# A change to a kernel

A Trainium2 kernel in Tile. Each change is traced through the code before it is run; then its result is given, and at the end why.

## The inputs

From the reference program:

~~~python
D_MODEL = 1024
BATCH = 1
SEQ = 512
DEPTH = 2
N_EVEN = (DEPTH + 1) // 2
N_ODD = DEPTH // 2
A_CHUNK = 128
A_GROUPS = 4
A_WIDTH = D_MODEL // 2
A_GROUP_DIM = A_WIDTH // A_GROUPS
B_HEADS = 8
B_NOPE = 64
B_ROPE = 32
B_VDIM = 64
B_Q_RANK = 384
B_KV_RANK = 256
B_BLOCK = 128
B_WIDTH = B_HEADS * B_VDIM
ROPE_THETA = 10000.0
EVEN_IN = 2 * A_WIDTH + B_Q_RANK + B_KV_RANK + B_ROPE
C_HEADS = 4
C_DK = D_MODEL // 2 // C_HEADS
C_DV = D_MODEL // C_HEADS
C_GATE_RANK = 16
C_GATE_TAU = 16.0
C_CHUNK = 64
ODD_IN = 2 * C_HEADS * C_DK + 2 * C_HEADS * C_DV + C_GATE_RANK
D_FF = 4 * D_MODEL
ALPHA = (2.0 * DEPTH) ** 0.25
BETA = (8.0 * DEPTH) ** -0.25
LN_EPS = 1e-5
kernel_name = "hybrid_gmlp_mla_gla_deepnorm"
_drawn_inputs = setup_inputs
def setup_inputs(seed: int = 0) -> dict:
    key = jax.random.key(seed)
    ks = jax.random.split(key, 26)
    def nrm(k, shape, scale):
        return jax.random.normal(k, shape, jnp.float32) * scale
    def gain(k, shape):
        return 1.0 + nrm(k, shape, 0.02)
    d = D_MODEL
    return {
        "x": nrm(ks[0], (BATCH, SEQ, d), 1.0),
        "positions": jnp.broadcast_to(jnp.arange(SEQ, dtype=jnp.int32), (BATCH, SEQ)),
        "ln1_g": gain(ks[1], (DEPTH, d)),
        "ln1_b": nrm(ks[2], (DEPTH, d), 0.02),
        "ln2_g": gain(ks[3], (DEPTH, d)),
        "ln2_b": nrm(ks[4], (DEPTH, d), 0.02),
        "w_in_even": nrm(ks[5], (N_EVEN, d, EVEN_IN), d ** -0.5),
        "a_w_s": nrm(ks[6], (N_EVEN, A_GROUPS, A_CHUNK, A_CHUNK), A_CHUNK ** -0.5),
        "a_b_s": 1.0 + nrm(ks[7], (N_EVEN, A_GROUPS, A_CHUNK), 0.1),
        "a_ln_g": gain(ks[8], (N_EVEN, A_GROUPS, A_GROUP_DIM)),
        "a_ln_b": nrm(ks[9], (N_EVEN, A_GROUPS, A_GROUP_DIM), 0.02),
        "b_q_norm": gain(ks[10], (N_EVEN, B_Q_RANK)),
        "b_kv_norm": gain(ks[11], (N_EVEN, B_KV_RANK)),
        "b_w_uq": nrm(ks[12], (N_EVEN, B_Q_RANK, B_HEADS * (B_NOPE + B_ROPE)), B_Q_RANK ** -0.5),
        "b_w_ukv": nrm(ks[13], (N_EVEN, B_KV_RANK, B_HEADS * (B_NOPE + B_VDIM)), B_KV_RANK ** -0.5),
        "w_out_even": nrm(ks[14], (N_EVEN, A_WIDTH + B_WIDTH, d), BETA * (A_WIDTH + B_WIDTH) ** -0.5),
        "w_in_odd": nrm(ks[15], (N_ODD, d, ODD_IN), d ** -0.5),
        "c_w_gate": nrm(ks[16], (N_ODD, C_GATE_RANK, C_HEADS * C_DK), C_GATE_RANK ** -0.5),
        "c_b_gate": nrm(ks[17], (N_ODD, C_HEADS * C_DK), 0.1),
        "c_ln_g": gain(ks[18], (N_ODD, C_DV)),
        "c_ln_b": nrm(ks[19], (N_ODD, C_DV), 0.02),
        "w_out_odd": nrm(ks[20], (N_ODD, C_HEADS * C_DV, d), BETA * (C_HEADS * C_DV) ** -0.5),
        "w_ff1": nrm(ks[21], (DEPTH, d, D_FF), d ** -0.5),
        "w_ff2": nrm(ks[22], (DEPTH, D_FF, d), BETA * D_FF ** -0.5),
    }
def setup_inputs(seed=0):
    import zlib
    import numpy as np
    out = dict(_drawn_inputs(seed))
    spreads = {}
    factors = {'a_b_s': 3.214,
     'a_ln_g': 34.892,
     'a_ln_b': 31.459,
     'b_q_norm': 8.0,
     'b_kv_norm': 8.0,
     'c_b_gate': 6.236,
     'c_ln_g': 26.301,
     'c_ln_b': 25.96}
    for name, (base, spread) in spreads.items():
        noise = np.random.default_rng([zlib.crc32(name.encode()), seed]).standard_normal(out[name].shape)
        drawn = base * np.exp(spread * noise) if base else spread * noise
        out[name] = __import__('jax').numpy.asarray(drawn.astype(out[name].dtype))
    for name, factor in factors.items():
        out[name] = (out[name] * factor).astype(out[name].dtype)
    return out
~~~

## The kernel

This version passes the check below. Parts that the changes do not touch are left out, as marked.

~~~python
import itertools
import math
from collections import deque
from contextlib import ExitStack
import numpy as np
import concourse.bass as bass
import concourse.tile as tile
from concourse import mybir
from concourse._compat import with_exitstack
F32 = mybir.dt.float32
F32R = mybir.dt.float32r
I32 = mybir.dt.int32
U8 = mybir.dt.uint8
AF = mybir.ActivationFunctionType
ALU = mybir.AluOpType
P = 128
D = 1024
S = 512
NT = S // P
KD = D // P
DFF = 4 * D
DEPTH = 2
ALPHA = (2.0 * DEPTH) ** 0.25
LN_EPS = 1e-5
A_WIDTH = 512
A_GROUPS = 4
B_HEADS, B_NOPE, B_ROPE, B_VDIM = 8, 64, 32, 64
B_QK = B_NOPE + B_ROPE
B_Q_RANK, B_KV_RANK = 384, 256
ROPE_THETA = 10000.0
HALF = B_ROPE // 2
C_HEADS, C_DK, C_DV = 4, 128, 256
C_GATE_RANK = 16
C_GATE_TAU = 16.0
WIDE, NARROW = (64, 32, 16), (8, 4, 2, 1)
NEG = -1.0e30
MAGIC_RSQRT = float(0x5F3759DF)
MAGIC_ROUND = 1.5 * 2.0**23
WG = 1024
def two_pi_parts():
    rest, parts = 2.0 * math.pi, []
    for _ in range(3):
        e = math.floor(math.log2(rest))
        q = 2.0 ** (e - 7)
        c = math.floor(rest / q) * q
        parts.append(c)
        rest -= c
    return parts + [float(np.float32(rest))]
class Fill:
    def __init__(self):
        self.q = deque()
        self.owed = 0.0
        self.left = 0.0
    def add(self, gen, w):
        self.q.append(gen)
        self.left += w
        return gen
    def _step(self):
        try:
            c = next(self.q[0])
            self.owed -= c
            self.left -= c
        except StopIteration:
            self.q.popleft()
    def run(self, w):
        self.owed = max(self.owed, -2.0) + w
        while self.q and self.owed > 0.0:
            self._step()
    def until(self, gen, w):
        if gen in self.q:
            while gen in self.q:
                self._step()
            self.owed = 0.0
            self.run(w)
    def drain(self):
        while self.q:
            self._step()
        self.owed = self.left = 0.0
@with_exitstack
def trunk(ctx: ExitStack, tc: tile.TileContext, a: dict, out: bass.AP):
    nc = tc.nc
    ctx.enter_context(tc.manual_schedule(engines={mybir.EngineType.PE}))
    const = ctx.enter_context(tc.tile_pool(name="const", bufs=1))
    wp = ctx.enter_context(tc.tile_pool(name="wp", bufs=8))
    sm = ctx.enter_context(tc.tile_pool(name="sm", bufs=6))
    ps = ctx.enter_context(tc.tile_pool(name="ps", bufs=1, space=bass.MemoryType.PSUM))
    XH = const.tile([P, KD, S], F32R, name="XH")
    XL = const.tile([P, KD, S], F32R, name="XL")
    XN = const.tile([P, NT, D], F32, name="XN")
    LG = const.tile([P, D], F32, name="LG")
    LB = const.tile([P, D], F32, name="LB")
    ident = const.tile([P, P], F32, name="ident")
    EPS = const.tile([P, 1], F32, name="EPS")
    nc.vector.memset(EPS, LN_EPS)
    BANKS = {"mm": 3, "sc": 2, "o": 1, "tp": 2}
    cycle = itertools.cycle(["mm", "sc", "mm", "sc", "mm", "o"])
    def bank(name, tag=None):
        tag = tag or next(cycle)
        return ps.tile([P, 512], F32, tag=tag, name=name, bufs=BANKS[tag])
    def granule(src, kb, cols, pool=wp, raw=None):
        n = kb * cols
        if raw is None:
            raw = wp.tile([P, WG], F32, tag="raw", name="raw", bufs=3)
        hi = pool.tile([P, WG], F32R, tag="whi", name="whi")
        lo = pool.tile([P, WG], F32R, tag="wlo", name="wlo")
        nc.sync.dma_start(raw[:, :n].rearrange("p (k c) -> p k c", k=kb), src.rearrange("(k p) c -> p k c", p=P))
        nc.scalar.copy(hi[:, :n], raw[:, :n])
        nc.vector.tensor_tensor(lo[:, :n], raw[:, :n], hi[:, :n].bitcast(F32), ALU.subtract)
        v = lambda x: x[:, :n].rearrange("p (k c) -> p k c", k=kb)
        return v(hi), v(lo)
    def weave(a, b, n):
        live = True
        while live:
            live = False
            for g, m in ((b, 1), (a, n)):
                for _ in range(m):
                    c = next(g, None)
                    if c is None:
                        break
                    live = True
                    yield c
    def granules(w, r0, rows, kb, cols, pool=wp):
        return [granule(w[r:r + kb * P, cols], kb, cols.stop - cols.start, pool) for r in range(r0, r0 + rows, kb * P)]
    def mm3(acc, lh, ll, rh, rl, first, last):
        nc.tensor.matmul(acc, lh, rh, start=first, stop=False)
        nc.tensor.matmul(acc, lh, rl, start=False, stop=False)
        nc.tensor.matmul(acc, ll, rh, start=False, stop=last)
    def split(hi, lo, src):
        nc.scalar.copy(hi, src)
        nc.vector.tensor_tensor(lo, src, hi.bitcast(F32), ALU.subtract)
    def rsqrt_(var, n, eps=LN_EPS):
        v = sm.tile([P, n], F32, tag=f"nv{n}", name="nv")
        w = sm.tile([P, n], F32, tag=f"nw{n}", name="nw")
        y = sm.tile([P, n], F32, tag=f"ny{n}", name="ny")
        t = sm.tile([P, n], F32, tag=f"nt{n}", name="nt")
        nc.vector.tensor_scalar(v, var, eps, None, ALU.add)
        nc.vector.tensor_scalar(w, var, eps, -0.5, ALU.add, ALU.mult)
        nc.vector.tensor_scalar(y.bitcast(I32), v.bitcast(I32), -0.5, MAGIC_RSQRT, ALU.mult, ALU.add)
        for _ in range(3):
            if n == 1:
                nc.vector.tensor_scalar(t, y, y, w, ALU.mult, ALU.mult)
            else:
                nc.vector.tensor_tensor(t, y, y, ALU.mult)
                nc.vector.tensor_tensor(t, t, w, ALU.mult)
            nc.vector.scalar_tensor_tensor(y, t, 1.5, y, ALU.add, ALU.mult)
        return y
    def tb(t):
        return slice(t * P, (t + 1) * P)
    def to_xT(src, k0, nk, t):
        for k in range(0, nk, 4):
            m = min(4, nk - k)
            pt = bank("xt", "tp")
            for j in range(m):
                nc.tensor.transpose(pt[:, j * P:(j + 1) * P], src[:, (k + j) * P:(k + j + 1) * P], ident)
            split(XH[:, k0 + k:k0 + k + m, tb(t)], XL[:, k0 + k:k0 + k + m, tb(t)],
                  pt[:, :m * P].rearrange("p (k c) -> p k c", k=m))
    def load_ln(g, b):
        nc.sync.dma_start(LG, g.partition_broadcast(P))
        nc.sync.dma_start(LB, b.partition_broadcast(P))
    def new_stats():
        return [sm.tile([P, 2, 6], F32, tag="st", name="st", bufs=8) for _ in range(NT)]
    def add_cols(t, cols, acc, first, stats=()):
        x = XN[:, t, cols]
        nc.vector.scalar_tensor_tensor(x, x, ALPHA if first else 1.0, acc, ALU.mult, ALU.add)
        n = (cols.stop - cols.start) // max(1, len(stats))
        for i, st in enumerate(stats):
            nc.vector.bn_stats(st, x[:, i * n:(i + 1) * n])
    def add_half(t, n, acc, first, stats):
        add_cols(t, slice(n * 512, (n + 1) * 512), acc, first, [stats[t][:, n]] if stats else ())
    def ln_block(t, stats):
        x = XN[:, t, :]
        mv = sm.tile([P, 2], F32, tag="mv", name="mv")
        nc.vector.bn_aggr(mv, stats)
        nc.vector.scalar_tensor_tensor(x, x, mv[:, 0:1], LG, ALU.subtract, ALU.mult)
        rs = rsqrt_(mv[:, 1:2], 1)
        nc.vector.scalar_tensor_tensor(x, x, rs, LB, ALU.mult, ALU.add)
    def ln_store(t, stats):
        x = XN[:, t, :]
        mv = sm.tile([P, 2], F32, tag="mv", name="mv")
        nc.vector.bn_aggr(mv, stats)
        ls = sm.tile([P, 8], F32, tag="mv", name="ls")
# ... lines 182 to 184 left out
        for c in (slice(0, 512), slice(512, D)):
            nc.vector.scalar_tensor_tensor(x[:, c], x[:, c], mv[:, 0:1], LG[:, c], ALU.subtract, ALU.mult)
        nc.vector.reciprocal(y, q)
        nc.vector.tensor_scalar(z, y, y, w, ALU.mult, ALU.mult)
        nc.vector.scalar_tensor_tensor(rs, z, 1.5, y, ALU.add, ALU.mult)
        for c in (slice(0, 512), slice(512, D)):
            nc.vector.scalar_tensor_tensor(x[:, c], x[:, c], rs, LB[:, c], ALU.mult, ALU.add)
            nc.sync.dma_start(out[tb(t), c], x[:, c])
    def norms(mm, stats, bt=None):
        for t in range(NT):
            mm(t, 0, 0, KD)
            yield
            mm(t, 1, 0, 6)
            if t > 0:
                (bt or block_T)(t - 1)
            mm(t, 1, 6, KD)
            ln_block(t, stats[t])
            yield
    def block_T(t):
        to_xT(XN[:, t, :], 0, KD, t)
    def act_stat(acc, lh, ll, g, per, ks, last):
        for k in ks:
            wh, wl = g[k // per]
            mm3(acc, lh[k], ll[k], wh[:, k % per], wl[:, k % per], k == 0, k == last)
    def in_order():
        return tc.manual_schedule(engines={mybir.EngineType.DVE})
    def xblk(t):
        return [XH[:, k, tb(t)] for k in range(KD)], [XL[:, k, tb(t)] for k in range(KD)]
    HALF_S, HK_, GF = S // 2, KD // 2, 2 * P
    PRODUCTS = {"P1": ("A11", "B11"), "P2": ("A12", "B21"), "p3": ("s4", "B22"), "p4": ("A22", "t4"),
                "p5": ("s1", "t1"), "p6": ("s2", "t2"), "p7": ("s3", "t3")}
    ff_T = {}
    def ff(layer, hp, fp, xp, out_proj, prefetch):
        w1, w2 = a["w_ff1"][layer], a["w_ff2"][layer]
        NG = DFF // 2 // GF
# ... lines 220 to 224 left out
        ops["A21"] = ops["s1"]
        def operand(n, t, src, which=(0, 1)):
            h, l = (z[:, :, (t % 2) * P:(t % 2 + 1) * P] for z in ops[n])
            src = src.rearrange("p (k c) -> p k c", k=HK_)
            if 0 in which:
                nc.scalar.copy(h, src)
            if 1 in which:
                nc.vector.tensor_tensor(l, src, h.bitcast(F32), ALU.subtract)
        def x_T(t):
            if t < 2:
                xs = [fp.tile([P, S], F32, tag="x", name="xr", bufs=4) for _ in range(2)]
            else:
                if t == 2:
                    kept.append(xp.tile([P, 2, 2, S], F32, tag="xk", name="xr2"))
                xs = [kept[0][:, t - 2, h] for h in range(2)]
            for h in range(2):
                pt = bank("xt", "tp")
                for j in range(HK_):
                    nc.tensor.transpose(pt[:, tb(j)], XN[:, t, (h * HK_ + j) * P:(h * HK_ + j + 1) * P], ident)
                xr[t, h] = xs[h]
                nc.scalar.copy(xs[h], pt)
                operand(f"A{1 + t // 2}{1 + h}", t, xs[h], (0, 1) if t < 2 else (0,))
        def x_lo(t):
            for h in range(2):
                operand(f"A{1 + t // 2}{1 + h}", t, xr[t, h], (1,))
        def x_sums():
            SUMS = (("s1", (2, 1), (2, 0), (2, 0)), ("s3", (0, 0), (2, 0), (0, 0)), ("s2", (0, 0), (2, 1), (2, 1)),
                    ("s4", (2, 1), (0, 1), (0, 1)))
            at = {}
            for n, x, y, to in (SUMS[1], SUMS[0], *SUMS[2:]):
                for t in range(2):
                    i, j, k = (xr[z[0] + t, z[1]] for z in (x, y, to))
                    at[n, t] = k
                    nc.vector.tensor_tensor(k, i, j, ALU.add if n == "s2" else ALU.subtract)
                if n in ("s1", "s4"):
                    yield
            for n in ("s1", "s3", "s2", "s4"):
                if n != "s1":
                    ops[n] = (xp.tile([P, HK_, HALF_S], F32R, tag=n + "h", name="sh"),
                              xp.tile([P, HK_, HALF_S], F32R, tag=n + "l", name="sl"))
# ... lines 265 to 272 left out
        BLOCK = {"B11": (0, 0), "B12": (0, 1), "B22": (1, 1), "B21": (1, 0)}
        SUM = {"t1": ("B11", "B12"), "t3": ("B12", "B22"), "t2": ("t1", "B22"), "t4": ("t2", "B21")}
        def load1(g, n):
            for m in (n,) if g == 0 else {"B11": ("B11", "B12"), "B21": ("B21",), "t1": ("B22",)}.get(n, ()):
                if g == 0 and m != "B22":
                    raw = wp.tile([P, WG], F32, tag="raw", name="raw", bufs=3)
                elif g == 0 or m in ("B11", "B12"):
                    raw = xp.tile([P, WG], F32, tag="cr", name="cr", bufs=2)
                else:
                    if g not in kept2:
                        kept2[g] = xp.tile([P, 2, WG], F32, tag="xk", name="cr2")
                    raw = kept2[g][:, m == "B21"]
                raws[g, m] = raw
                nc.sync.dma_start(raw.rearrange("p (k c) -> p k c", k=HK_), w1v(*BLOCK[m], g))
        def sum1(g, n):
            if n in SUM and (g, n) not in raws:
                x, y = SUM[n]
                raws[g, n] = raws[g, x]
                nc.vector.tensor_tensor(raws[g, n], raws[g, x], raws[g, y], ALU.add)
        def pair(spare=None):
            if spare is not None:
                return [xp.tile([P, WG], F32R, tag=t, name="ws", **({"bufs": 2} if t == "cr" else {})) for t in spare]
            return wp.tile([P, WG], F32R, tag="whi", name="whi"), wp.tile([P, WG], F32R, tag="wlo", name="wlo")
        EARLY = {"B11": ("s2h", "s2l"), "B21": ("s3h", "s3l"), "B12": ("s4h", "s4l")}
        LAST = [("s4h", "s4l"), ("s3h", "s3l"), ("s2h", "s2l"), ("cr", "cr")]
        def terms1(g, n):
            sum1(g, n)
            raw = raws[g, n]
            if (g, n) == (0, "B22"):
                his = [hp.tile([P, HK_, P], F32R, tag="hh", name="wh") for _ in range(2)]
                los = [hp.tile([P, HK_, P], F32R, tag="hl", name="wl") for _ in range(2)]
# ... lines 304 to 310 left out
        def load2(c, n, half):
            r = half * 2048 + c * GF
            raw = wp.tile([P, WG], F32, tag="raw", name="raw", bufs=3)
            nc.sync.dma_start(raw.rearrange("p (k c) -> p k c", k=2),
                              w2[r:r + GF, n * 512:(n + 1) * 512].rearrange("(k p) c -> p k c", p=P))
            raws["w2", c, n, half] = raw
        def terms2(c, n, half):
            raw = raws.pop(("w2", c, n, half))
            hi, lo = pair(LAST[(c - NG + 2) * 2 + half] if c >= NG - 2 and n == 1 else None)
            split(hi, lo, raw)
            v = lambda x: x.rearrange("p (k c) -> p k c", k=2)
            got_w["w2", c, n, half] = v(hi), v(lo)
        hq = {}
        turns = itertools.cycle("xq")
        def scratch(g):
            return fp.tile([P, S], F32, name="r", **({"tag": "x", "bufs": 4} if g and next(turns) == "x" else {"tag": "q"}))
        def relu2(g, i, j, src, into=None):
            hh = hp.tile([P, 2, HALF_S], F32R, tag="hh", name="hh")
            hl = hp.tile([P, 2, HALF_S], F32R, tag="hl", name="hl")
            r = into if into is not None else scratch(g)
            f = lambda z: z.rearrange("p j t -> p (j t)")
            nc.scalar.activation(r, src, AF.Relu)
            nc.scalar.activation(r, r, AF.Square)
            nc.scalar.copy(f(hh), r)
            late.append(lambda: nc.vector.tensor_tensor(f(hl), r, f(hh).bitcast(F32), ALU.subtract))
            hq[g][i, j] = hh, hl
        late = []
        def flush():
            while late:
                late.pop(0)()
        banks, state = {}, {}
        RELEASED = {"P1": "a", "P2": "a", "p3": "c", "p4": "d", "p5": "e", "p6": "b", "p7": "d"}
        def mul(acc, op, w, first):
            xh, xl = ops[op]
            his, los = w
            for j in range(2):
                d = acc[:, j * HALF_S:(j + 1) * HALF_S]
                for k in range(HK_):
                    for i, (l, r) in enumerate(((his[j][:, k], xh[:, k]), (his[j][:, k], xl[:, k]), (los[j][:, k], xh[:, k]))):
                        nc.tensor.matmul(d, l, r, start=first and j == k == i == 0, stop=j == 1 and k == HK_ - 1 and i == 2,
                                         skip_group_check=True)
        def plain(i, j, k):
            hq.setdefault(0, {})
            if k == 0:
                banks[0, i, j] = bank("f1")
            mul(banks[0, i, j], f"A{i + 1}{k + 1}", got_w[0, f"B{k + 1}{j + 1}"], k == 0)
            if k == 1:
                relu2(0, i, j, banks[0, i, j])
        def product(g, n):
# ... lines 360 to 367 left out
            V = LG[:, g % 2 * 512:(g % 2 + 1) * 512]
            X = LB[:, g % 2 * 512:(g % 2 + 1) * 512]
            bk = lambda z: banks[g, z]
            hq.setdefault(g, {})
            def step(name, needs, fn):
                if name not in done and needs <= done:
                    done.add(name)
                    fn()
            def c22():
                r = scratch(g)
                nc.vector.tensor_tensor(r, X, bk("d"), ALU.subtract)
                relu2(g, 1, 1, r, r)
            def c12():
                nc.vector.tensor_tensor(bk("c"), X, bk("c"), ALU.subtract)
                relu2(g, 0, 1, bk("c"))
            def c21():
                nc.vector.tensor_tensor(bk("d"), bk("d"), V, ALU.subtract)
                relu2(g, 1, 0, bk("d"))
            step("p1s", {"P1"}, lambda: nc.scalar.copy(V, bk("a")))
            step("V", {"p1s", "p6"}, lambda: nc.vector.tensor_tensor(V, bk("b"), V, ALU.subtract))
            step("X", {"V", "p5"}, lambda: nc.vector.tensor_tensor(X, V, bk("e"), ALU.subtract))
            step("C11", {"P2"}, lambda: relu2(g, 0, 0, bk("a")))
            step("C22", {"X", "p7"}, c22)
            step("C12", {"X", "p3"}, c12)
            step("C21", {"V", "C22", "p4"}, c21)
        def ff2_half(c, n, t):
            acc = bank("f2")
            i, tc_ = t // 2, slice(t % 2 * P, (t % 2 + 1) * P)
            for k in range(4):
                hh, hl = hq[c][i, k // 2]
                wh, wl = got_w["w2", c, n, k // 2]
                mm3(acc, hh[:, k % 2, tc_], hl[:, k % 2, tc_], wh[:, k % 2], wl[:, k % 2], k == 0, k == 3)
            add_half(t, n, acc, c == 0, None)
        LATER = ("P1", "p5", "p7", "p6", "p3", "P2", "p4")
        slots, wseq = [], []
        def put_group(g):
            slots.extend((g, n) for n in LATER)
            wseq.extend((g, n) for n in ("B11", "t1", "t3", "t2", "B22", "B21", "t4"))
        def put_chunk(c):
            slots.extend(("w2", c, n, t) for n in range(2) for t in range(NT))
            wseq.extend(("w2", c, n, h) for n in range(2) for h in range(2))
# ... lines 409 to 411 left out
        for c in range(1, NG - 2):
            for g in (c,) if c < mid else (c, c + 1) if c == mid else (c + 1,):
                put_group(g)
            put_chunk(c)
# ... lines 416 to 420 left out
        place = {w: i for i, w in enumerate(wseq)}
        at = {"load": 0, "terms": 0}
        LOADS, TERMS = 6, 6
        def upto(n, loads=None):
            while at["load"] < min(len(wseq), n + (LOADS if loads is None else loads)):
                w = wseq[at["load"]]
                at["load"] += 1
                (load2(*w[1:]) if w[0] == "w2" else load1(*w))
            while at["terms"] < min(len(wseq), n):
                w = wseq[at["terms"]]
                i = at["terms"]
                at["terms"] += 1
                if w[0] != "w2":
                    sum1(*w)
                if i + 1 < at["load"] and wseq[i + 1][1] in SUM and wseq[i + 1] != (w[0], "t1"):
                    sum1(*wseq[i + 1])
                (terms2(*w[1:]) if w[0] == "w2" else terms1(*w))
        todo = 0
        for _ in out_proj:
# ... lines 440 to 452 left out
        for i, s in enumerate(slots):
            if s[0] == "w2":
                need = max(place["w2", s[1], s[2], 1], place["w2", s[1], s[2], 0])
                if s[1] == 0:
                    next(sums, None)
                    upto(max(need + 1, 8 + i // 2))
                else:
                    upto(min(need + 1 + TERMS, need + 1 + 2 * (s[3] + 1)))
                flush()
# ... lines 462 to 470 left out
        ahead = iter(prefetch or ())
        def close_mm(t, n, acc, o, m, k0, k1):
            i, tc_ = t // 2, slice(t % 2 * P, (t % 2 + 1) * P)
            for k in range(k0, k1):
                c = NG - 2 + k // 4
                hh, hl = hq[c][i, k // 2 % 2]
                wh, wl = got_w["w2", c, n, k // 2 % 2]
                mm3(acc, hh[:, k % 2, tc_], hl[:, k % 2, tc_], wh[:, k % 2, o:o + m], wl[:, k % 2, o:o + m], k == 0, k == KD - 1)
        def close_final():
            for t in range(NT):
                last = t == NT - 1
                st = sm.tile([P, 4, 6], F32, tag="st", name="st", bufs=8)
                for cols in (slice(0, 512), slice(512, 768), slice(768, D)) if last else (slice(0, 512), slice(512, D)):
                    m = cols.stop - cols.start
                    acc = bank("f2")[:, :m]
                    close_mm(t, cols.start // 512, acc, cols.start % 512, m, 0, KD)
                    add_cols(t, cols, acc, False, [st[:, i] for i in range(cols.start // 256, cols.stop // 256)])
                ln_store(t, st)
        def close_blocks():
            stats, accs = new_stats(), {}
            def mm(t, n, k0, k1):
                if k0 == 0:
                    accs[n] = bank("f2")
                close_mm(t, n, accs[n], 0, 512, k0, k1)
                if k1 == KD:
                    add_half(t, n, accs[n], False, stats)
            for _ in norms(mm, stats):
                got.extend(load() for load in itertools.islice(ahead, 1))
        (close_final if layer == DEPTH - 1 else close_blocks)()
        return got
    def even_mixer(mp):
        w_in = a["w_in_even"][0]
        KT = XN[:B_QK].rearrange("p t (h s) -> p (t h) s", s=S)
        V = mp.tile([P, NT, B_HEADS, B_VDIM], F32, name="V")
        UT = mp.tile([P, 4, S], F32, name="UT")
        GQ = mp.tile([P, 640], F32, name="GQ")
        AG, AB, CM = LG[:, :A_WIDTH], LG[:, A_WIDTH:], LB[:, 512:]
        BS = GQ[:, :512].rearrange("p (g t) -> p g t", g=A_GROUPS)
        WST = mp.tile([P, A_GROUPS, P], F32, name="WST")
        POSI = mp.tile([P, NT], I32, name="POSI")
        POS = mp.tile([P, NT], F32, name="POS")
        INV = mp.tile([P, HALF], F32, name="INV")
        ANG = mp.tile([P, NT, HALF], F32, name="ANG")
        KR_ = mp.tile([P, NT, HALF], F32, name="KRD")
        SIN = mp.tile([P, NT, HALF], F32, name="SIN")
        COS = mp.tile([P, NT, HALF], F32, name="COS")
        c0 = 2 * A_WIDTH
        def load_x(t):
            for n in range(2):
                nc.sync.dma_start(XN[:, t, n * 512:(n + 1) * 512], a["x"][0, tb(t), n * 512:(n + 1) * 512])
        nc.sync.dma_start(ident, a["c_ident"])
        load_x(0)
        gkv = [granule(w_in[r:r + 2 * P, c0 + 384:c0 + 672], 2, 288, raw=UT[:, 0:2].rearrange("p f s -> p (f s)") if r == 6 * P else None)
               for r in range(0, D, 2 * P)]
        for t in range(1, NT):
            load_x(t)
        nc.sync.dma_start(GQ[:, :384], a["b_q_norm"][0].partition_broadcast(P))
        nc.sync.dma_start(GQ[:, 384:], a["b_kv_norm"][0].partition_broadcast(P))
        nc.sync.dma_start(POSI, a["positions"][0].rearrange("(t p) -> p t", p=P))
        nc.sync.dma_start(INV, a["c_inv"].partition_broadcast(P))
        def angles():
            nc.vector.tensor_copy(POS, POSI)
            nc.vector.tensor_tensor(ANG, POS.unsqueeze(2).broadcast_to([P, NT, HALF]),
                                    INV.unsqueeze(1).broadcast_to([P, NT, HALF]), ALU.mult)
            nc.vector.tensor_scalar(KR_, ANG, 1.0 / (2.0 * math.pi), MAGIC_ROUND, ALU.mult, ALU.add)
            nc.vector.tensor_scalar(KR_, KR_, -MAGIC_ROUND, None, ALU.add)
            for c in two_pi_parts():
                nc.vector.scalar_tensor_tensor(ANG, KR_, -c, ANG, ALU.mult, ALU.add)
            nc.vector.tensor_scalar(ANG, ANG, 3.1415925, -3.1415925, ALU.min, ALU.max)
            nc.scalar.activation(SIN, ANG, AF.Sin)
            nc.scalar.activation(ANG, ANG, AF.Abs)
            nc.vector.tensor_scalar(ANG, ANG, -1.0, math.pi / 2.0, ALU.mult, ALU.add)
            nc.scalar.activation(COS, ANG, AF.Sin)
        def rope(dst, src, t, h):
            x = src.rearrange("p h (two d) -> p h two d", two=2)
            o = dst.rearrange("p h (two d) -> p h two d", two=2)
            shp = [P, h, 2, HALF]
            m1 = mp.tile([P, 4, 2, HALF], F32, tag="m1", name="m1", bufs=2)
            m2 = mp.tile([P, 4, 2, HALF], F32, tag="m2", name="m2", bufs=2)
            bc = lambda z: z[:, t].unsqueeze(1).unsqueeze(1).broadcast_to(shp)
            nc.vector.tensor_tensor(m1[:, :h], x, bc(COS), ALU.mult)
            nc.vector.tensor_tensor(m2[:, :h], x, bc(SIN), ALU.mult)
            nc.vector.tensor_tensor(o[:, :, 0], m1[:, :h, 0], m2[:, :h, 1], ALU.subtract)
            nc.vector.tensor_tensor(o[:, :, 1], m1[:, :h, 1], m2[:, :h, 0], ALU.add)
        chs = [mp.tile([P, 5, P], F32R, tag="ch", name="ch", bufs=NT) for _ in range(NT)]
        cls = [mp.tile([P, 5, P], F32R, tag="cl", name="cl", bufs=NT) for _ in range(NT)]
        cns, krs = {}, []
        def latent(t, g, k0, nk, n):
            acc = bank("c", "mm")
            r = nk * P
            act_stat(acc[:, :n], *xblk(t), g, 2, range(KD), KD - 1)
            cn = mp.tile([P, 384], F32, tag="cn", name="cn", bufs=3)
            ss = sm.tile([P, 1], F32, tag="ss", name="ss")
            nc.scalar.activation(cn[:, :r], acc[:, :r], AF.Square, scale=float(r) ** -0.5, accum_out=ss)
            rs = rsqrt_(ss, 1)
            nc.vector.scalar_tensor_tensor(cn[:, :r], acc[:, :r], rs, GQ[:, k0 * P:k0 * P + r], ALU.mult, ALU.mult)
            if k0:
                kr = mp.tile([P, 1, B_ROPE], F32, tag="kr", name="kr", bufs=NT)
                rope(kr, acc[:, r:n].unsqueeze(1), t, 1)
                krs.append(kr)
            cns[t, k0] = cn
        def latent_T(t, k0, nk):
            pt = bank("ct", "tp")
            cn = cns.pop((t, k0))
            for j in range(nk):
                nc.tensor.transpose(pt[:, j * P:(j + 1) * P], cn[:, j * P:(j + 1) * P], ident)
            split(chs[t][:, k0:k0 + nk], cls[t][:, k0:k0 + nk], pt[:, :nk * P].rearrange("p (k c) -> p k c", k=nk))
        ckv = lambda t: latent(t, gkv, 3, 2, 288)
        cq = lambda t: latent(t, gq, 0, 3, 384)
        ckv_T = lambda t: latent_T(t, 3, 2)
        cq_T = lambda t: latent_T(t, 0, 3)
        def gelu2(dst, x):
            g = mp.tile([P, S], F32, tag="gl", name="gl", bufs=2)
            nc.scalar.activation(g, x, AF.Square, scale=math.sqrt(0.044715))
            nc.vector.scalar_tensor_tensor(g, g, 1.0, x, ALU.add, ALU.mult)
            nc.scalar.activation(g, g, AF.Tanh, scale=math.sqrt(2.0 / math.pi))
            nc.vector.scalar_tensor_tensor(dst, g, 1.0, x, ALU.add, ALU.mult)
        def u_gen(f, g):
            acc = bank("u", "mm")
            jc = slice(f % 2 * P, (f % 2 + 1) * P)
            for k in range(KD):
                wh, wl = g[k // 4]
                mm3(acc, wh[:, k % 4, jc], wl[:, k % 4, jc], XH[:, k], XL[:, k], k == 0, k == KD - 1)
                if k == KD - 1:
                    gelu2(UT[:, f], acc)
                yield 0.64
        vgs, ybs = {}, {}
        def v_gen(t, g):
            acc = bank("v", "mm")
            xh, xl = xblk(t)
            for k in range(KD):
                act_stat(acc, xh, xl, g, 2, [k], KD - 1)
                if k == KD - 1:
                    v_norm(t, acc)
                yield 0.64
        def v_norm(t, acc):
            vg = mp.tile([P, 5, P], F32, tag="ch", name="vg", bufs=NT)[:, :A_GROUPS]
            gelu2(vg.rearrange("p g d -> p (g d)"), acc)
            st = sm.tile([P, A_GROUPS, 6], F32, tag="st4", name="st4")
            mv = sm.tile([P, A_GROUPS, 2], F32, tag="mv4", name="mv4")
# ... lines 611 to 614 left out
            for i in range(A_GROUPS):
                ag = AG[:, i * P:(i + 1) * P]
                ab = AB[:, i * P:(i + 1) * P]
                nc.vector.scalar_tensor_tensor(vg[:, i], vg[:, i], mv[:, i, 0:1], ag, ALU.subtract, ALU.mult)
                nc.vector.scalar_tensor_tensor(vg[:, i], vg[:, i], rs[:, i:i + 1], ab, ALU.mult, ALU.add)
            vgs[t] = vg
        def mix(t):
            acc = bank("mix", "mm")
            for i in range(A_GROUPS):
                nc.tensor.matmul(acc[:, i * P:(i + 1) * P], vgs[t][:, i], WST[:, i], start=True, stop=True)
            ya = mp.tile([P, A_GROUPS, P], F32, tag="ya", name="ya", bufs=2)
            nc.vector.tensor_tensor(ya, acc.rearrange("p (g t) -> p g t", g=A_GROUPS), BS, ALU.add)
            nc.vector.scalar_tensor_tensor(ya, UT[:, :, tb(t)], 0.5, ya, ALU.mult, ALU.mult)
            split(XH[:, 0:4, tb(t)], XL[:, 0:4, tb(t)], ya)
        def y_T(t):
            to_xT(ybs[t], 4, 4, t)
        def mix_gen(t):
            mix(t)
            yield 0.9
        def yT_gen(t):
            y_T(t)
            yield 0.45
        qns, kns, qts = {}, {}, {}
        def kv_gen(t):
            kn = kns[t] = mp.tile([P, B_HEADS, B_QK], F32, tag="kn", name="kn", bufs=1)
            nc.gpsimd.tensor_copy(kn[:, :, B_NOPE:], krs[t].broadcast_to([P, B_HEADS, B_ROPE]))
            for n in range(2):
                acc = bank("kv", "mm")
                wh, wl = ukv[n]
                for k in range(2):
                    mm3(acc, chs[t][:, 3 + k], cls[t][:, 3 + k], wh[:, k], wl[:, k], k == 0, k == 1)
                av = acc.rearrange("p (h d) -> p h d", h=4)
                nc.scalar.copy(kn[:, 4 * n:4 * n + 4, :B_NOPE], av[:, :, :B_NOPE])
                nc.vector.tensor_copy(V[:, t, 4 * n:4 * n + 4, :], av[:, :, B_NOPE:])
                yield 1.28
        def q_gen(t):
            qn = qns[t] = mp.tile([P, B_HEADS, B_QK], F32, tag="qn", name="qn", bufs=1)
            for n in range(2):
                acc = bank("q", "mm")
                for k in range(3):
                    wh, wl = uq[n][k // 2]
                    mm3(acc[:, :384], chs[t][:, k], cls[t][:, k], wh[:, k % 2], wl[:, k % 2], k == 0, k == 2)
                av = acc[:, :384].rearrange("p (h d) -> p h d", h=4)
                nc.scalar.copy(qn[:, 4 * n:4 * n + 4, :B_NOPE], av[:, :, :B_NOPE])
                rope(qn[:, 4 * n:4 * n + 4, B_NOPE:], av[:, :, B_NOPE:], t, 4)
                yield 1.44
        def head_T(dst, src):
            for n in range(2):
                pt = bank("qkt", "tp")
                for j in range(4):
                    nc.tensor.transpose(pt[:B_QK, j * P:(j + 1) * P], src[:, 4 * n + j, :], ident)
                nc.scalar.copy(dst[:, 4 * n:4 * n + 4, :], pt[:B_QK].rearrange("p (k c) -> p k c", k=4))
                yield 0.43
        def kT_gen(t):
            yield from head_T(KT[:, :, tb(t)], kns[t])
        def qT_gen(t):
            qt = qts[t] = mp.tile([P, B_HEADS, P], F32, tag="qt", name="qt", bufs=3)
            yield from head_T(qt[:B_QK], qns[t])
        prs, pTs, os, dens = {}, {}, {}, {}
        def scores(t, h):
            N = (t + 1) * P
            if h == 0:
                dens[t] = sm.tile([P, B_HEADS], F32, tag="den", name="den")
            sc = bank("sc", "sc")
            nc.tensor.matmul(sc[:, :N], qts[t][:B_QK, h, :], KT[:, h, :N], start=True, stop=True)
            pr = prs[t, h] = mp.tile([P, S], F32, tag="pr", name="pr", bufs=3)
            mx = sm.tile([P, 1], F32, tag="mx", name="mx")
            nc.vector.tensor_tensor_reduce(pr[:, :N], sc[:, :N], CM[:, S - N:], scale=B_QK ** -0.5, scalar=-3.0e38,
                                           op0=ALU.add, op1=ALU.max, accum_out=mx)
            nc.vector.tensor_scalar(mx, mx, -1.0, None, ALU.mult)
            nc.scalar.activation(pr[:, :N], pr[:, :N], AF.Exp, bias=mx, accum_out=dens[t][:, h:h + 1])
        def probs_T(t, h):
            N = (t + 1) * P
            pr = prs.pop((t, h))
            pt = bank("pt", "tp")
            for j in range(t + 1):
                nc.tensor.transpose(pt[:, j * P:(j + 1) * P], pr[:, j * P:(j + 1) * P], ident)
            pT = pTs[t, h] = mp.tile([P, S], F32, tag="pT", name="pT", bufs=2)
            nc.scalar.copy(pT[:, :N], pt[:, :N])
        def weighted(t, h):
            if h == 0:
                os[t] = bank("o", "o").rearrange("p (h d) -> p h d", h=B_HEADS)
            pT = pTs.pop((t, h))
            for j in range(t + 1):
                nc.tensor.matmul(os[t][:, h, :], pT[:, j * P:(j + 1) * P], V[:, j, h, :], start=j == 0, stop=j == t)
            if h == B_HEADS - 1:
                rec = sm.tile([P, B_HEADS], F32, tag="rec", name="rec")
                nc.vector.reciprocal(rec, dens[t])
                yb = mp.tile([P, 5 * P], F32, tag="cl", name="yb", bufs=NT)[:, :512]
                nc.vector.tensor_tensor(yb.rearrange("p (h d) -> p h d", h=B_HEADS), os[t],
                                        rec.unsqueeze(2).broadcast_to([P, B_HEADS, B_VDIM]), ALU.mult)
                ybs[t] = yb
        def heads_of(t):
            return itertools.chain(kT_gen(t), qT_gen(t))
        idle = mp.tile([P, P], F32, tag="cn", name="idle", bufs=3)
        nc.vector.memset(idle, 0.0)
        def warm(n):
            acc = bank("warm", "o")
            for i in range(n):
                nc.tensor.matmul(acc[:, :P], idle, idle, start=True, stop=True)
        warm(6)
        to_xT(XN[:, 0, :], 0, KD, 0)
        warm(10)
        to_xT(XN[:, 1, :], 0, KD, 1)
        angles()
        ckv(0)
        to_xT(XN[:, 2, :], 0, KD, 2)
        ckv(1)
        to_xT(XN[:, 3, :], 0, KD, 3)
        ckv(2)
        ckv_T(0)
        ckv(3)
        ckv_T(1)
        gq = granules(w_in, 0, D, 2, slice(c0, c0 + 384))
        cq(0)
        ckv_T(2)
        cq(1)
        ckv_T(3)
        cq(2)
        cq_T(0)
        cq(3)
        gu = {0: granules(w_in, 0, D, 4, slice(0, 256))}
        ukv = [granule(a["b_w_ukv"][0][:, n * 512:(n + 1) * 512], 2, 512) for n in range(2)]
        uq = [[granule(a["b_w_uq"][0][k0 * P:(k0 + nk) * P, n * 384:(n + 1) * 384], nk, 384)
               for k0, nk in ((0, 2), (2, 1))] for n in range(2)]
        nc.sync.dma_start(LB[:, 512:], a["c_causal"])
        nc.sync.dma_start(AG, a["a_ln_g"][0].rearrange("g d -> (g d)").partition_broadcast(P))
        nc.sync.dma_start(AB, a["a_ln_b"][0].rearrange("g d -> (g d)").partition_broadcast(P))
        nc.sync.dma_start(BS.rearrange("p g t -> p (g t)"), a["a_b_s"][0].rearrange("g t -> (g t)").partition_broadcast(P))
        WS = mp.tile([P, A_GROUPS, P], F32, tag="ya", name="ws", bufs=2)
# ... lines 745 to 750 left out
        for g in range(A_GROUPS):
            nc.tensor.transpose(wst[:, g * P:(g + 1) * P], WS[:, g], ident)
        nc.scalar.copy(WST.rearrange("p g t -> p (g t)"), wst)
        cq_Ts = map(cq_T, (1, 2, 3))
        for g, n in ((kv_gen(0), None), (cq_Ts, 1), (u0, 3), (q_gen(0), None), (cq_Ts, 1), (u0, None), (cq_Ts, 1),
                     (weave(heads_of(0), u1, 1), None)):
            for _ in itertools.islice(g, n):
                pass
        steps = [(t, h) for t in range(NT) for h in range(B_HEADS)]
        def u_later(f):
            if f == 2:
                gu[2] = granules(w_in, 0, D, 4, slice(256, 512))
            yield from u_gen(f, gu[f // 2 * 2])
        vw = []
        def v_later(t):
            if t == 0:
                vw.extend(granules(w_in, 0, D, 2, slice(A_WIDTH, 2 * A_WIDTH)))
            yield from v_gen(t, vw)
        segments = (
            lambda: [(kv_gen(1), 2.56), (q_gen(1), 2.88), (kT_gen(1), 0.86), (kv_gen(2), 2.56), (qT_gen(1), 0.86),
                     (q_gen(2), 2.88), (kT_gen(2), 0.86)],
            lambda: [(kv_gen(3), 2.56), (qT_gen(2), 0.86), (q_gen(3), 2.88), (kT_gen(3), 0.86), (u_later(2), 5.12),
                     (qT_gen(3), 0.86)],
            lambda: [(u_later(3), 5.12), (v_later(0), 5.12), (v_later(1), 5.12)],
            lambda: [(v_later(2), 5.12), (mix_gen(0), 0.9), (yT_gen(0), 0.45), (mix_gen(1), 0.9), (yT_gen(1), 0.45),
                     (v_later(3), 5.12), (mix_gen(2), 0.9), (yT_gen(2), 0.45)],
        )
        out_gs, out_accs = [], {}
        def out_begin():
            acc = bank("op", "mm")
            for k in range(KD):
                act_stat(acc, *xblk(0), out_gs, 2, [k], KD - 1)
                yield 0.64
            out_accs[0, 0] = acc, KD
# ... lines 785 to 804 left out
        for t in range(NT):
            load_x(t)
        return mix, y_T, out_gs, out_accs
    def out_steps(gs, stats, accs):
        def mm(t, n, k0, k1):
            if (t, n) not in accs:
                accs[t, n] = bank("op"), 0
            acc, done = accs[t, n]
            act_stat(acc, *xblk(t), gs[n], 2, range(max(k0, done), k1), KD - 1)
            if k1 == KD:
                add_half(t, n, acc, True, stats)
        return norms(mm, stats, lambda t: ff_T["now"](t))
    def out_proj_even(left):
        mix, y_T, gs0, accs = left
        w = a["w_out_even"][0]
        load_ln(a["ln1_g"][0], a["ln1_b"][0])
        gs = gs0, granules(w, 0, D, 2, slice(512, D))
        stats = new_stats()
        steps = out_steps(gs, stats, accs)
        next(steps)
        mix(3)
        y_T(3)
        return steps
    def odd_mixer(mp, v0_granules):
        w_in = a["w_in_odd"][0]
        HK, HV = C_HEADS * C_DK, C_HEADS * C_DV
        V = mp.tile([P, NT, HV], F32, name="V1")
        G = mp.tile([P, NT, HV], F32, name="G1")
        R2 = 2 * C_GATE_RANK
        WGR = LG[:3 * R2, :S]
        CG, CB, RST = LB[:, :C_DV], LB[:, C_DV:2 * C_DV], LB[:, 2 * C_DV:]
        BG = mp.tile([P, C_HEADS], F32, name="BG")
        MK = mp.tile([P, 5, P], U8, name="MK")
        SC = 1.0 / C_GATE_TAU
        SLOT = 2.8
        ZB = 2
        done = set()
        def nat_gen(dst, c0, n, ts, g, gated):
            for t in ts:
                acc = bank("vg", "sc")
                xh, xl = xblk(t)
                d = dst[:, t, n * 512:(n + 1) * 512]
                for k in range(KD):
                    act_stat(acc, xh, xl, g, 2, [k], KD - 1)
                    if k == KD - 1 and gated:
                        th = mp.tile([P, S], F32, tag="e", name="th", bufs=3)
                        nc.scalar.activation(th, acc, AF.Tanh, scale=0.5)
                        nc.vector.scalar_tensor_tensor(d, th, 1.0, acc, ALU.add, ALU.mult)
                    elif k == KD - 1:
                        nc.scalar.copy(d, acc)
                    if k == KD - 1:
                        done.add((gated, t, n))
                    yield 0.64
        def nat(dst, c0, n, gated=False, ts=range(NT), g=None):
            g = g or granules(w_in, 0, D, 2, slice(c0 + n * 512, c0 + (n + 1) * 512))
            yield from nat_gen(dst, c0, n, ts, g, gated)
        qks = {}
        def qk_gen(h):
            kq = qks[h] = mp.tile([P, 2 * S + 2 * WIDE[0]], F32, tag="kq", name="kq", bufs=2)
            for dst, c0, scale in ((kq[:, S:2 * S], h * P, C_DK ** -0.5), (kq[:, :S], HK + h * P, 1.0)):
                wh, wl = granule(w_in[:, c0:c0 + P], KD, P)
                acc = bank("qk", "sc")
                for k in range(KD):
                    mm3(acc, wh[:, k], wl[:, k], XH[:, k], XL[:, k], k == 0, k == KD - 1)
                    if k == KD - 1:
                        nc.scalar.mul(dst, acc, scale)
                    yield 0.64
        bs = {}
        def gates(wz):
            es = []
            for h in range(C_HEADS):
                lg = bank("lg", ("mm", "mm", "mm", "o")[h])
                nc.tensor.matmul(lg, wz[:, h * P:(h + 1) * P], wz[:, S:], start=True, stop=True)
                e = mp.tile([P, S], F32, tag="b", name="b", bufs=C_HEADS)
                la = mp.tile([P, S], F32, tag=("at", "qb", "kh", "at")[h], name="la", bufs=3)
# ... lines 880 to 890 left out
        def chunk_steps(h):
            kq, b = qks[h], bs[h]
            k_, q = kq[:, :S], kq[:, S:2 * S]
            at = mp.tile([P, NT, P], F32, tag="at", name="at", bufs=3)
# ... lines 895 to 898 left out
            def prepare(H):
# ... lines 900 to 902 left out
                e = mp.tile([P, S], F32, tag="e", name="e", bufs=3)
# ... lines 904 to 906 left out
                x = mp.tile([P, S], F32, tag="xl", name="xl", bufs=2)
# ... lines 908 to 938 left out
            qb = mp.tile([P, S], F32, tag="qb", name="qb", bufs=3)
            e = mp.tile([P, S], F32, tag="e", name="e", bufs=3)
# ... lines 941 to 943 left out
            ebl = sm.tile([P, NT], F32, tag="ebl", name="ebl")
            nc.scalar.activation(ebl.unsqueeze(2), bl, AF.Exp, scale=SC)
            e2 = mp.tile([P, S], F32, tag="e", name="e2", bufs=3)
# ... lines 947 to 955 left out
            kh = mp.tile([P, NT, P], F32, tag="kh", name="kh", bufs=3)
            nc.scalar.copy(kh[:, :NT - 1].rearrange("p c d -> p (c d)"), pt[:, :(NT - 1) * P])
            heads[h] = (at, qb, kh, ebl)
        def head_out(h, tag="mm"):
# ... lines 960 to 962 left out
            for c2 in range(0, NT, 2):
                op = bank("o1", tag).rearrange("p (c d) -> p c d", c=2)
                bst = sm.tile([P, 2, 6], F32, tag="bs", name="bs")
                mv = sm.tile([P, 2, 2], F32, tag="mv2", name="mv2")
                for c in (c2, c2 + 1):
                    o = op[:, c - c2]
                    sn = None
                    if c < NT - 1:
                        u = bank("su", "o")[:, :C_DV]
                        nc.tensor.matmul(u, kh[:, c], V[:, c, hv], start=True, stop=True)
                        sn = mp.tile([P, C_DV], F32, tag="state", name="state", bufs=3)
# ... lines 974 to 985 left out
                nm = sm.tile([P, 2], F32, tag="nm", name="nm")
                nc.vector.scalar_tensor_tensor(nm, mv[:, :, 0], -1.0, rs, ALU.mult, ALU.mult)
                z = mp.tile([P, 2, C_DV], F32, tag="z", name="z", bufs=ZB)
# ... lines 989 to 1009 left out
        mraw = wp.tile([P, WG], F32, tag="raw", name="mraw", bufs=3)
# ... lines 1011 to 1014 left out
        zraw = wp.tile([P, WG], F32, tag="raw", name="zraw", bufs=3)[:, :KD * C_GATE_RANK]
        zraw = zraw.rearrange("p (k c) -> p k c", k=KD)
        zw = wp.tile([P, WG], F32R, tag="whi", name="zw")[:, :3 * KD * R2]
        zw = zw.rearrange("p (k r two c) -> p k r two c", k=KD, r=3, two=2)
        wz = wp.tile([P, WG], F32R, tag="wlo", name="wz")[:3 * R2]
# ... lines 1020 to 1025 left out
        acc = bank("zg", "sc")[:3 * R2]
# ... lines 1027 to 1063 left out
        def y_T(t, h0, nh):
            to_xT(G[:, t, h0 * C_DV:(h0 + nh) * C_DV], 2 * h0, 2 * nh, t)
        def part(t, n):
            acc = bank("op", "mm")
            for k in range(4):
                act_stat(acc, *xblk(t), gs[n], 2, [k], KD - 1)
                yield 0.64
            accs[t, n] = acc, 4
        def early():
            y_T(0, 0, 2)
            yield 0.43
            y_T(1, 0, 2)
            yield 0.43
            yield from part(0, 0)
            y_T(2, 0, 2)
            yield 0.43
            y_T(3, 0, 2)
            yield 0.43
            yield from part(1, 0)
            yield from part(0, 1)
# ... lines 1084 to 1096 left out
    with tc.tile_pool(name="m0", bufs=1) as mp:
# ... lines 1098 to 1100 left out
    with (tc.tile_pool(name="h0", bufs=8) as hp, tc.tile_pool(name="f0", bufs=2) as fp,
          tc.tile_pool(name="x0", bufs=1) as xp, in_order()):
        v0 = ff(0, hp, fp, xp, steps, load_v0)
    with tc.tile_pool(name="m1", bufs=1) as mp:
        steps = out_proj_odd(odd_mixer(mp, v0))
    with (tc.tile_pool(name="h1", bufs=8) as hp, tc.tile_pool(name="f1", bufs=2) as fp,
          tc.tile_pool(name="x1", bufs=1) as xp, in_order()):
# ... lines 1108 to 1121 left out
_INS = ["x", "positions", "ln1_g", "ln1_b", "ln2_g", "ln2_b", "w_in_even", "a_w_s", "a_b_s", "a_ln_g", "a_ln_b",
        "b_q_norm", "b_kv_norm", "b_w_uq", "b_w_ukv", "w_out_even", "w_in_odd", "c_w_gate", "c_b_gate", "c_ln_g",
        "c_ln_b", "w_out_odd", "w_ff1", "w_ff2"]
def kernel(**inputs):
# ... lines 1126 to 1130 left out
    for name in _INS + sorted(consts):
        arr = np.ascontiguousarray(inputs[name] if name in inputs else consts[name])
        arrays[f"in_{name}"] = arr
        args[name] = nc.dram_tensor(f"in_{name}", arr.shape, mybir.dt.from_np(arr.dtype), kind="ExternalInput").ap()
    out = nc.dram_tensor("out_0", (1, S, D), F32, kind="ExternalOutput").ap()
# ... lines 1136 to 1140 left out
~~~

## The check

Each version is built for the chip and then run in the instruction-level simulator with its race detector on. The run must end, and the outputs must be finite and agree with the reference within bounds. A version can fail by a data race, a semaphore race, a deadlock, NaN or inf, wrong values, a read of memory that it has not written, or a refusal by the build. The simulator fills memory that was never written with NaN and refuses most reads of bytes that still belong to an earlier tile. Tile gives a tile its slot at its first write; tiles of one tag take their slots in the order in which the code first writes them, while other ready work may be reordered; a deadlock over slots is found when the kernel is built.

## Change 1, to the kernel above

~~~diff
--- before.py
+++ after.py
@@ -97,15 +97,15 @@
     def bank(name, tag=None):
         tag = tag or next(cycle)
         return ps.tile([P, 512], F32, tag=tag, name=name, bufs=BANKS[tag])
-    def granule(src, kb, cols, pool=wp, raw=None):
+    def granule(src, kb, cols, pool=wp, raw=None, later=None):
         n = kb * cols
         if raw is None:
             raw = wp.tile([P, WG], F32, tag="raw", name="raw", bufs=3)
         hi = pool.tile([P, WG], F32R, tag="whi", name="whi")
         lo = pool.tile([P, WG], F32R, tag="wlo", name="wlo")
         nc.sync.dma_start(raw[:, :n].rearrange("p (k c) -> p k c", k=kb), src.rearrange("(k p) c -> p k c", p=P))
-        nc.scalar.copy(hi[:, :n], raw[:, :n])
-        nc.vector.tensor_tensor(lo[:, :n], raw[:, :n], hi[:, :n].bitcast(F32), ALU.subtract)
+        make = lambda: split(hi[:, :n], lo[:, :n], raw[:, :n])
+        make() if later is None else later.append(make)
         v = lambda x: x[:, :n].rearrange("p (k c) -> p k c", k=kb)
         return v(hi), v(lo)
     def weave(a, b, n):
@@ -520,7 +520,9 @@
                 nc.sync.dma_start(XN[:, t, n * 512:(n + 1) * 512], a["x"][0, tb(t), n * 512:(n + 1) * 512])
         nc.sync.dma_start(ident, a["c_ident"])
         load_x(0)
-        gkv = [granule(w_in[r:r + 2 * P, c0 + 384:c0 + 672], 2, 288, raw=UT[:, 0:2].rearrange("p f s -> p (f s)") if r == 6 * P else None)
+        terms = []
+        gkv = [granule(w_in[r:r + 2 * P, c0 + 384:c0 + 672], 2, 288, later=terms,
+                       raw=UT[:, 0:2].rearrange("p f s -> p (f s)") if r == 6 * P else None)
                for r in range(0, D, 2 * P)]
         for t in range(1, NT):
             load_x(t)
@@ -555,10 +557,14 @@
         chs = [mp.tile([P, 5, P], F32R, tag="ch", name="ch", bufs=NT) for _ in range(NT)]
         cls = [mp.tile([P, 5, P], F32R, tag="cl", name="cl", bufs=NT) for _ in range(NT)]
         cns, krs = {}, []
-        def latent(t, g, k0, nk, n):
+        def latent_mm(t, g, n):
             acc = bank("c", "mm")
+            act_stat(acc[:, :n], *xblk(t), g, 2, range(KD), KD - 1)
+            return acc
+        def latent(t, g, k0, nk, n, acc=None):
+            if acc is None:
+                acc = latent_mm(t, g, n)
             r = nk * P
-            act_stat(acc[:, :n], *xblk(t), g, 2, range(KD), KD - 1)
             cn = mp.tile([P, 384], F32, tag="cn", name="cn", bufs=3)
             ss = sm.tile([P, 1], F32, tag="ss", name="ss")
             nc.scalar.activation(cn[:, :r], acc[:, :r], AF.Square, scale=float(r) ** -0.5, accum_out=ss)
@@ -575,7 +581,7 @@
             for j in range(nk):
                 nc.tensor.transpose(pt[:, j * P:(j + 1) * P], cn[:, j * P:(j + 1) * P], ident)
             split(chs[t][:, k0:k0 + nk], cls[t][:, k0:k0 + nk], pt[:, :nk * P].rearrange("p (k c) -> p k c", k=nk))
-        ckv = lambda t: latent(t, gkv, 3, 2, 288)
+        ckv = lambda t, acc=None: latent(t, gkv, 3, 2, 288, acc)
         cq = lambda t: latent(t, gq, 0, 3, 384)
         ckv_T = lambda t: latent_T(t, 3, 2)
         cq_T = lambda t: latent_T(t, 0, 3)
@@ -713,11 +719,15 @@
             for i in range(n):
                 nc.tensor.matmul(acc[:, :P], idle, idle, start=True, stop=True)
         warm(6)
-        to_xT(XN[:, 0, :], 0, KD, 0)
-        warm(10)
-        to_xT(XN[:, 1, :], 0, KD, 1)
+        with tc.manual_schedule(engines={mybir.EngineType.Activation, mybir.EngineType.DVE}):
+            to_xT(XN[:, 0, :], 0, KD, 0)
+            for make in terms:
+                make()
+            warm(8)
+            acc = latent_mm(0, gkv, 288)
+            to_xT(XN[:, 1, :], 0, KD, 1)
         angles()
-        ckv(0)
+        ckv(0, acc)
         to_xT(XN[:, 2, :], 0, KD, 2)
         ckv(1)
         to_xT(XN[:, 3, :], 0, KD, 3)
~~~

### Trace

1. Hunks in the diff's order.
 - `granule`: gains `later=None`. The two term instructions become `make = lambda: split(hi[:, :n], lo[:, :n], raw[:, :n])`, run at once or appended. Touches tags `raw` (3 slots), `whi` and `wlo` (8 each in `wp`).
 - `even_mixer`: `terms = []`, and the four `gkv` granules pass `later=terms`. The fourth still uses `UT[:, 0:2]` as raw.
 - `latent` is split into `latent_mm(t, g, n)` and the rest, with optional `acc`. Touches PSUM tag `mm` (3 banks).
 - The `ckv` lambda takes `acc=None`.
 - Start-up: `to_xT` of block 0, the four makes, `warm(8)`, `latent_mm(0, ...)` and `to_xT` of block 1 stand in a `manual_schedule` of Activation and DVE. `ckv(0, acc)` follows `angles()`.

2. `granule` without `later`. Is the emitted work the same? `split` issues `nc.scalar.copy(hi, src)` then `nc.vector.tensor_tensor(lo, src, hi.bitcast(F32), ALU.subtract)`. With sliced arguments these are exactly the removed lines: same engines, dtypes and shapes, and `hi[:, :n].bitcast(F32)` is the same view. `split` is defined below `granule`, but in the same function `trunk`, and every call of `granule` runs later, after `split` is defined, so the name is bound. All other granules (such as `gq`, `gu`, `ukv`, `uq`) take `make()` at once.

3. Do the four lambdas catch the wrong tiles? `hi`, `lo`, `raw`, `n` are locals of one call of `granule`, and each call has its own scope. The list comprehension makes four calls, r = 0, 256, 512, 768. Make 0 holds raw slot 0, make 1 slot 1, make 2 slot 2, make 3 the `UT` view. n = 2*288 = 576, at most 1024. The loop name `make` in `even_mixer` is a different variable and is not read by the lambdas.

4. Who writes the `gkv` terms before their first read? `return v(hi), v(lo)` builds only views of tiles not yet written; a slot comes at the first write. The first matmul that reads them is `latent_mm(0, gkv, 288)`, and it stands after `for make in terms: make()`. `ckv(1)`, `ckv(2)`, `ckv(3)` stand later still. Columns: `wh[:, k % 2]` is 288 wide, 576 = 2*288 all written by the copy and subtract. The question of a NaN from unwritten terms closes at that loop.

5. Slots of `raw`. Three DMAs of `gkv` take slots 0, 1, 2; the fourth goes to `UT`. The next `raw` in the code is `gq[0]`, whose `granules(w_in, 0, D, 2, ...)` call is after `ckv_T(1)`. Its DMA waits for the release of raw 0, whose last reader is make 0's DVE subtract. That subtract waits only for its DMA, its ACT copy and the DVE work in front. No load in front of it on the sync queue needs a slot that the makes must free: after `gkv` come `load_x(1..3)`, into `XN`, then the `GQ`, `POSI` and `INV` loads into single-tile buffers. The load queue therefore advances without the makes.

6. Slots of `whi`/`wlo`. First writes have moved from the granule calls into the block. Does another tile of those tags get written between? Between the comprehension and the block there are loads, `chs`, `cls` (tags `ch`, `cl`), `idle` (tag `cn`) and `warm(6)`; none uses `whi` or `wlo`. Order stays gkv 0..3, then gq 0..3: eight slots, and `gu` waits for `gkv` to be read by `ckv(3)`, which is earlier in the PE order.

7. `UT[:, 0:2]` as raw. DMA writes it, make 3's ACT copy and DVE subtract read it, and `gelu2(UT[:, f], acc)` writes it later. The reads are now traced after `load_x(1..3)` but still before any `u_gen` runs (u work begins after `gu` is loaded). Tile tracks write-after-read through its access history, so the semaphore wait comes from the traced order.

8. PE order, which is manual throughout: `warm(6)`, 8 transposes of block 0, `warm(8)`, 24 matmuls of 288 columns, 8 transposes of block 1, 8 of block 2, matmuls of `ckv(1)`, and so on. ACT order within the block: copy for k=0 and k=4 of block 0, four hi copies, two copies for block 1. DVE: the same sequence with subtracts.
 Could these cycle? Block 0 copies wait on the transposes, which wait on `ident`, `XN[:, 0]` and `warm(6)`; the last waits on `nc.vector.memset(idle, 0.0)`, traced before the block. The hi copies wait on DMAs only. The latent matmuls wait on both. The transposes of block 1 need `tp` banks: two in all, taken by block 0 for k=0 and k=4, freed by the block 0 copies and subtracts, which stand in front of the makes. Block 1's copies wait for those transposes, and nothing in front of them on ACT or DVE needs block 1. Every wait points backwards in the traced order; no cycle.

9. PSUM of `acc`. `bank("c", "mm")` is taken once, before `to_xT` of block 1, and does not advance `cycle`. Bank 1 of 3 is held until `ckv(0, acc)` reads it with ACT Square, the DVE multiply, and `rope`. `ckv(1)` and `ckv(2)` take the other two; `ckv(3)` waits for bank 1. Do the readers of bank 1 need anything behind `ckv(3)`? They need `COS`, `SIN` and `GQ`, all from `angles()` and loads, and `rsqrt_` of `ss`, which comes from `acc` itself. No. The accumulation group has start at k=0 and the last matmul at k=7 with `stop=last`, with nothing between into that bank. The Trainium skill's PSUM page says a first_mm clears only its own bank's bits, so the transposes in the `tp` banks do not disturb it; and the group is complete before them.

10. Values read by `latent_mm(0)`. `xblk(0)` reads `XH[:, k, 0:128]` for k 0..7, written by `to_xT(..., 0, KD, 0)` earlier in the block. `to_xT` of block 1 writes columns 128..255 only, disjoint from them. `latent` now sets `r` after the matmuls, and `acc[:, :r]`, `acc[:, r:n]` are 256 and 32 columns as before. `cq` passes no `acc`, so it calls `latent_mm(t, gq, 384)`, the old path. `if acc is None` compares identity only, safe for a tile.

11. `idle` and the `cn` tag: `idle` is one of 3 slots, read last by `warm(8)`. `cn` of `ckv(0)` and `ckv(1)` take the others; `ckv(2)` takes the slot of `idle` after the warm-up matmuls, which stand in front on PE. `warm` banks use tag `o` with one slot, written only by PE; both remain before the first other user. Changing 10 to 8 alters no result, since that bank is never read.

12. Is the new context legal? `manual_schedule(engines={...})` nests under the PE one, just as `in_order()` nests a DVE one around `ff`. The name `EngineType.Activation` is not printed elsewhere in the kernel, though the Trainium skill's DMA page names the engine pair `{SP, Activation}`. Leaving the context, `angles()` may be moved by the scheduler, but its data are `POS`, `ANG`, `KR_`, `SIN`, `COS`, which no block instruction touches.

13. Does the new local `acc` of `even_mixer` shadow anything? Every nested function printed that uses `acc` assigns it or takes it as a parameter. Lines 745 to 750 and 785 to 804 are left out; they are unchanged, and printed lines give no use of `terms` or an outer `acc`. `v_norm` is partly left out and receives `acc` as an argument.

14. Weighing. No memory grows and arithmetic is the same. The riskiest new access is the read of the `gkv` terms, whose writes moved; it is closed by `for make in terms: make()` in front of `latent_mm(0, gkv, 288)`. The second risk is a cycle between three in-order engines, closed by step 8. The forecast is that the version passes, with a small remainder for the builder's treatment of an in-order ACT section.

Verdict before the run: it passes the check (chance of passing: 92 in 100).

### Result

The version passed the check. It also gave the right result on a Trainium2 chip.

## Why change 1 passed

A near version read memory that it had not written, or went out of bounds:

~~~text
RuntimeError: Attempt to read data for sbuf tensor COS_90 (id: 23) accessed memory that's uninitialized
~~~

From that version to this one:

~~~diff
--- before.py
+++ after.py
@@ -558,8 +558,12 @@
         cls = [mp.tile([P, 5, P], F32R, tag="cl", name="cl", bufs=NT) for _ in range(NT)]
         cns, krs = {}, []
-        def latent(t, g, k0, nk, n):
+        def latent_mm(t, g, n):
             acc = bank("c", "mm")
+            act_stat(acc[:, :n], *xblk(t), g, 2, range(KD), KD - 1)
+            return acc
+        def latent(t, g, k0, nk, n, acc=None):
+            if acc is None:
+                acc = latent_mm(t, g, n)
             r = nk * P
-            act_stat(acc[:, :n], *xblk(t), g, 2, range(KD), KD - 1)
             cn = mp.tile([P, 384], F32, tag="cn", name="cn", bufs=3)
             ss = sm.tile([P, 1], F32, tag="ss", name="ss")
@@ -578,5 +582,5 @@
                 nc.tensor.transpose(pt[:, j * P:(j + 1) * P], cn[:, j * P:(j + 1) * P], ident)
             split(chs[t][:, k0:k0 + nk], cls[t][:, k0:k0 + nk], pt[:, :nk * P].rearrange("p (k c) -> p k c", k=nk))
-        ckv = lambda t: latent(t, gkv, 3, 2, 288)
+        ckv = lambda t, acc=None: latent(t, gkv, 3, 2, 288, acc)
         cq = lambda t: latent(t, gq, 0, 3, 384)
         ckv_T = lambda t: latent_T(t, 3, 2)
@@ -721,7 +725,8 @@
                 make()
             warm(8)
-            ckv(0)
+            acc = latent_mm(0, gkv, 288)
             to_xT(XN[:, 1, :], 0, KD, 1)
         angles()
+        ckv(0, acc)
         to_xT(XN[:, 2, :], 0, KD, 2)
         ckv(1)
~~~

The easiest thing to break was the order of `angles()` and the rotary step. `latent` with `k0` = 3 calls `rope(kr, acc[:, r:n].unsqueeze(1), t, 1)`, which multiplies by `bc(COS)` and `bc(SIN)`. Their only printed writers are the two `nc.scalar.activation(..., AF.Sin)` lines in `angles()`.

Tile derives a read-after-write dependency only from a write traced before the read. In the near version `ckv(0)` stood inside the block, ahead of `angles()`, so `rope` read `COS` with no writer to wait for. The message names `COS_90` as uninitialized, which fits `nc.vector.tensor_tensor(m1[:, :h], x, bc(COS), ALU.mult)`, likely the refused instruction since it precedes the `SIN` read.

This version brings forward only `latent_mm(0, gkv, 288)`. That part reads `XH`, `XL` and the `gkv` terms, all written by `to_xT(XN[:, 0, :], 0, KD, 0)` and the `make()` loop before it. `ckv(0, acc)` stays after `angles()`. The held bank is one of three `mm` banks; `ckv(1)` and `ckv(2)` use the others, and `ckv(3)` waits for readers already traced.

The trace in hindsight. The forecast was right. Step 4 closed the deferred terms, steps 8 and 9 the engine order and the held bank. The order that the near version got wrong was covered only in passing: step 1 noted that `ckv(0, acc)` follows `angles()`, and step 9 said its readers need `COS` and `SIN` "all from `angles()` and loads". No step asked whether those writes are traced before the rotary read, and step 14 ranked the `gkv` terms as the riskiest access instead. Step 12 left the Activation section and the spelling of `EngineType.Activation` open, and step 13 rested partly on left-out lines; the run settles both for this version.

To carry over. When matmuls are brought forward by splitting a helper, list every tile that the helper's remaining part reads, such as a table built by a later call, and check that each one's writer is traced before that part.
